# A change to a kernel

A Trainium2 kernel in raw Bass. Each change is traced through the code before it is run; then its result is given, and at the end why.

## The inputs

From the reference program:

~~~python
D_MODEL = 1024
BATCH = 1
SEQ = 256
DEPTH = 2
N_MIXERS = 2
N_A = (DEPTH + 1) // 2
N_B = DEPTH // 2
LRU_WIDTH = D_MODEL
N_LRU_BLOCKS = 4
LRU_BLOCK = LRU_WIDTH // N_LRU_BLOCKS
CONV_WIDTH = 4
LRU_C = 8.0
A_MIN = 0.9
A_MAX = 0.999
HEAD_DIM = 64
N_HEADS = D_MODEL // HEAD_DIM
Q_BLOCK = 128
D_FF = int(math.ceil(8 * D_MODEL / 3 / 256)) * 256
RMS_EPS = 1e-6
DEPTH_2 = 1
MOBA_HEADS = 8
MOBA_HEAD_DIM = 64
MOBA_BLOCK = 256
MOBA_TOPK = 3
MOBA_Q_CHUNK = 64
DIFF_HEADS = 4
DIFF_HEAD_DIM = 64
ATTN_Q_BLOCK = 128
ROPE_THETA = 10000.0
N_GROUPS = 4
EXPERTS_PER_GROUP = 8
N_EXPERTS = N_GROUPS * EXPERTS_PER_GROUP
EXPERT_TOPK = 2
D_EXPERT = 512
NORM_EPS = 1e-6
NEG_INF = -1e30
MOBA_WIDTH = MOBA_HEADS * MOBA_HEAD_DIM
DIFF_QK_WIDTH = DIFF_HEADS * 2 * DIFF_HEAD_DIM
DIFF_V_WIDTH = DIFF_HEADS * 2 * DIFF_HEAD_DIM
_SEGMENTS = (MOBA_WIDTH, MOBA_WIDTH, MOBA_WIDTH, DIFF_QK_WIDTH, DIFF_QK_WIDTH, DIFF_V_WIDTH, D_MODEL, D_MODEL)
IN_WIDTH = sum(_SEGMENTS)
def setup_inputs(seed=0):
    out = dict(first_inputs(seed))
    for name, value in second_inputs(seed + 1).items():
        if name != "x":
            out[name + "_2"] = value
    return out
def setup_inputs(seed=0):
    import zlib
    import numpy as np
    out = dict(_drawn_inputs(seed))
    spreads = {}
    factors = {'lru_gate_b': 8.0,
     'b_ada_2': 3.224,
     'norm1_g_2': 8.0,
     'lambda_q1_2': 8.0,
     'lambda_k1_2': 8.0,
     'lambda_k2_2': 8.0,
     'diff_subln_g_2': 8.0,
     'norm2_g_2': 5.242,
     'b_group_2': 7.684,
     'b_expert_2': 8.0,
     'final_g_2': 2.949}
    for name, (base, spread) in spreads.items():
        noise = np.random.default_rng([zlib.crc32(name.encode()), seed]).standard_normal(out[name].shape)
        drawn = base * np.exp(spread * noise) if base else spread * noise
        out[name] = jnp.asarray(drawn.astype(out[name].dtype))
    for name, factor in factors.items():
        out[name] = (out[name] * factor).astype(out[name].dtype)
    return out
~~~

## The kernel

This version passes the check below. Parts that the changes do not touch are left out, as marked.

~~~python
from contextlib import ExitStack
import numpy as np
import concourse.bass as bass
from concourse import mybir
F32 = mybir.dt.float32
F32R = mybir.dt.float32r
BF16 = mybir.dt.bfloat16
I32 = mybir.dt.int32
ALU = mybir.AluOpType
ACT = mybir.ActivationFunctionType
AX_X = mybir.AxisListType.X
P = 128
SEQ = 256
D = 1024
KC = D // P
TC = SEQ // P
D_FF = 2816
FFN_COLS = 256
FFN_STEPS = D_FF // FFN_COLS
HEADS = 16
HD = 64
N_EXP, N_GRP, GRP = 32, 4, 8
D_EXP = 512
EC = D_EXP // P
SLOTS = 2 * SEQ
SC = SLOTS // P
WIN = 32
# ... lines 28 to 36 left out
C_ID, C_AFTER, C_BEFORE, C_ONES, C_ROT, C_STICK, C_NEG = 0, 128, 256, 384, 512, 640, 1024
# ... lines 38 to 41 left out
R_MIX, R_FFN, R_BIN, R_CW, R_CB, R_GB, R_LAM, R_BOUT, R_FIN1, N_ROWS_A = 0, 16, 32, 48, 80, 88, 104, 112, 120, 128
R_N1, R_N2, R_FIN, R_ADA, R_SUB, N_ROWS_B = 0, 8, 16, 24, 72, 73
UNITS = (["rec0", "rec1", "gates", "gb0", "gb1", "lo0", "lo1"] + [f"ffn0_{i}" for i in range(FFN_STEPS)]
         + ["q0", "q1", "k0", "k1", "v0", "v1", "wo0", "wo1"] + [f"ffn1_{i}" for i in range(FFN_STEPS)]
         + ["qm", "km", "vm", "qd", "kd", "vd", "gm0", "gm1", "gd0", "gd1", "pm", "pd", "out0", "out1"])
RING = [n for n in UNITS if not n.startswith("ffn")]
RING.insert(RING.index("lo1") + 1, "ada")
PLACES = 3
UNIT = 4096
FFN_UNIT = 6144
MATRIX = 4096
EXPERT = 3 * MATRIX
# ... lines 54 to 64 left out
TILE_NO = {n: i for i, n in enumerate(TILES)}
SUMMED = [n for n in UNITS if n[:2] in ("lo", "wo") or n[:3] in ("ffn", "out")]
LAST_TILE = {"rec0": "rec1", "rec1": "rec3", "gb0": "gb1", "gb1": "gb3", "gates": "gate3_1", "q0": "q1", "q1": "q3", "k0": "k1",
             "k1": "k3", "v0": "v1", "v1": "v3", "qm": "qm1", "km": "km1", "vm": "vm1", "qd": "qd1", "kd": "kd1", "vd": "vd1",
# ... lines 69 to 79 stand in the diff
def summed_by(name):
    return SUMMED.index(name) + 1
ADA_UNITS = 24
ADA_GROUP = 2
ADA_EARLY = 4
ADA_FROM = (4, 6, 8, 10, 12, 14, 16, 18, 20, 22, 23)
def program(nc, a, mod_dram, out):
    with ExitStack() as ctx:
# ... lines 88 to 91 left out
        with (nc.sbuf_tensor("parts", [P, EXPERT], F32R) as parts, nc.sbuf_tensor("parts_f", [P, EXPERT], F32R) as parts_f,
              nc.sbuf_tensor("parts_0", [P, UNIT], F32R) as parts_0, nc.sbuf_tensor("parts_1", [P, UNIT], F32R) as parts_1,
              nc.sbuf_tensor("parts_2", [P, UNIT], F32R) as parts_2):
# ... lines 95 to 99 left out
        with nc.sbuf_tensor("big_parts", [P, 2048 + 9728], F32R) as big_parts:
            pass
        with nc.sbuf_tensor("big_half", [P, 2 * (2048 + 9728)], BF16) as big_half:
            pass
        big = sb("big", [P, 2048 + 9728])
        with nc.sbuf_tensor("cst_parts", [P, N_CONST], F32R) as cst_parts:
# ... lines 106 to 108 left out
        with nc.sbuf_tensor("rstd_half", [P, 2 * SEQ], BF16) as count_half:
# ... lines 110 to 119 left out
        ps = ctx.enter_context(nc.psum_tensor("ps", [P, 8, 512], F32))
        ident = cst[:, C_ID:C_ID + P]
        after = cst[:, C_AFTER:C_AFTER + P]
        before = cst[:, C_BEFORE:C_BEFORE + P]
# ... lines 124 to 134 left out
        hT = fm(0)
        WORK = 2048
# ... lines 137 to 153 left out
        qm, km = fm(WORK, 4), fm(WORK + 1024, 4)
        vm = flat(WORK + 2048, 1024).rearrange("p (c f) -> p c f", c=TC)
        gd = fm(WORK + 1024)
        qd, kd = fm(WORK + 3072, 4), fm(WORK + 4096, 4)
        vd = flat(WORK + 5120, 1024).rearrange("p (c f) -> p c f", c=TC)
# ... lines 159 to 163 left out
        ada_place = [wbuf[:, at:at + UNIT // 2].rearrange("p (j f) -> p j f", j=ADA_GROUP) for at in (6 * MATRIX + UNIT, 6 * MATRIX + UNIT + UNIT // 2)]
# ... lines 165 to 193 left out
        row_slot, row_slot_t, row_used = (flat(at, SEQ // WIN * N_EXP) for at in (4608, 4864, 1536))
# ... lines 195 to 197 left out
        HI_AT = (FFN_UNIT, 0)
        X_AT = (MATRIX, FFN_UNIT + MATRIX)
        x_part = [parts_f[:, at:at + KC * SEQ].rearrange("p (k t) -> p k t", k=KC) for at in X_AT]
        merged_part = x_part
        xq_part = [parts_f[:, at:at + KC * SEQ].rearrange("p (k t) -> p k t", k=KC) for at in (FFN_UNIT, FFN_UNIT + KC * SEQ)]
        o_part = [big_parts[:, 0:KC * SEQ].rearrange("p (k t) -> p k t", k=KC), xq_part[0]]
        fh_before = (0, KC + 4)
        qm_part = [region.rearrange("p (k t) -> p k t", k=4) for region in (big_parts[:, WORK:WORK + 1024], parts[:, 2 * MATRIX:2 * MATRIX + 1024])]
        qd_part = [parts[:, at:at + 1024].rearrange("p (k t) -> p k t", k=4) for at in (2 * MATRIX + 1024, 2 * MATRIX + 2048)]
        eps_col = small[:, 396:397]
        def col(row, table=0):
            i = row + (N_ROWS_A if table else 0)
            return cols[:, i:i + 1]
# ... lines 211 to 225 left out
        h_part, h_ready = sem("h_part"), sem("h_ready")
# ... lines 227 to 230 left out
        ffn_g, ffn_gu, ffn_silu, ffn_hid, ffn_hid_hi, ffn_hid_lo = (
            sem(n) for n in ("ffn_g", "ffn_gu", "ffn_silu", "ffn_hid", "ffn_hid_hi", "ffn_hid_lo"))
        fh_hi, fh_lo, fg_hi, fg_lo, fu_hi, fu_lo, fd_hi, fd_lo = (
            sem(n) for n in ("fh_hi", "fh_lo", "fg_hi", "fg_lo", "fu_hi", "fu_lo", "fd_hi", "fd_lo"))
# ... lines 235 to 265 left out
        def unit_view(name):
            at = RING.index(name) % PLACES * UNIT
            v = ring_a[:, at:at + UNIT]
            if name == "gates":
                return v.rearrange("p (g n c d) -> p g n c d", g=2, n=4, c=2)
            if name[:2] in ("lo", "wo", "pm", "pd") or name[:3] == "out":
                return v.rearrange("p (k f) -> p k f", k=4)
# ... lines 273 to 285 stand in the diff
            n = v.shape[1] // 2
            return [v[:, i * n:(i + 1) * n] for i in range(2)]
        def ffn_views(slot):
            v = ring_f[:, slot * FFN_UNIT:(slot + 1) * FFN_UNIT]
            return (v[:, 0:2048].rearrange("p (k f) -> p k f", k=KC), v[:, 2048:4096].rearrange("p (k f) -> p k f", k=KC),
                    v[:, 4096:6144].rearrange("p (k f) -> p k f", k=2))
        def ffn_part(i, k):
            return [parts[:, (2 * i + q) * 2048:(2 * i + q + 1) * 2048].rearrange("p (k f) -> p k f", k=k) for q in range(2)]
        fg_part, fu_part, fd_part, fd_part_last = ffn_part(0, KC), ffn_part(1, KC), ffn_part(2, 2), ffn_part(0, 2)
        def ffn_loads(layer, n):
            return (6, 5)[n % 2] * layer + n // 2 + 1
        def unit_source(name):
# ... lines 298 to 312 left out
            if name == "pm":
                return krows(a["w_proj_moba_2"][0], 0)
            if name == "pd":
                return krows(a["w_proj_diff_2"][0], 0)
            if name in ("q0", "q1", "k0", "k1", "v0", "v1"):
                return columns(a["attn_w_qkv"][0], 2 * "qkv".index(name[0]) + i)
            return columns(a["w_in_2"][0], ["qm", "km", "vm", "qd", "kd", "vd", "gm0", "gm1", "gd0", "gd1"].index(name))
        load_count = {}
        for i, name in enumerate(RING):
            s = i % PLACES
            load_count[name] = (s, 1 + sum(1 for m in load_count if load_count[m][0] == s and m not in ("gates", "ada")))
        def wait_unit(eng, name):
            s, n = load_count[name]
            eng.wait_ge(a_loaded[s], 16 * n)
        def wait_used(eng, name):
            if name == "ada":
                eng.wait_ge(ada_used, ADA_UNITS)
            elif name in SUMMED:
                eng.wait_ge(unit_summed, summed_by(name))
            elif name in GATE_UNITS:
                eng.wait_ge(gate_done, 2 * GATE_UNITS.index(name) + 2)
            else:
                eng.wait_ge(tile_done, TILE_NO[LAST_TILE[name]] + 1)
# ... lines 336 to 348 left out
        def window(start, w):
            at = nc.s_assert_within(start + w * WIN, 0, SLOTS, skip_runtime_bounds_check_because="w * WIN is less than the expert's slots, which end by SLOTS, or w is 0")
            return bass.ds(at, WIN)
# ... lines 352 to 356 left out
        def load_gate_up(eng, s, e, ms=(0, 1)):
            for m, w in enumerate(("w_gate_2", "w_up_2")):
                if m not in ms:
                    continue
                eng.dma_start(gu_place[s][:, m], a[w][0, bass.ds(e, 1)].rearrange("e (p k) f -> p (e k) f", k=KC)).then_inc(gu_loaded[s], 16)
# ... lines 362 to 365 left out
        def _(sp):
            sp.dma_start(xT[:], a["x"].rearrange("p (k t) -> p k t", k=KC)).then_inc(x_in, 16)
            def load_unit(name):
                n = RING.index(name)
                if n >= PLACES:
                    wait_used(sp, RING[n - PLACES])
                s, _ = load_count[name]
                dst = unit_view(name)
                if name == "gates":
                    for g in range(2):
                        for b in range(4):
                            ins = sp.dma_start(dst[:, g, b], a["lru_gate_w"][0, g, b].rearrange("(c p) d -> p c d", p=P))
                            ins.then_inc(gates_in, 16)
                    return
                sp.dma_start(dst, unit_source(name)).then_inc(a_loaded[s], 16)
            def load_ffn(layer, i, slot, free=None):
                g, u, dn = ffn_views(slot)
                if free is not None:
                    sp.wait_ge(fu_lo, free)
# ... lines 385 to 387 left out
                if free is not None:
                    sp.wait_ge(fd_lo, free)
                sp.dma_start(dn, w_out[bass.ds(i * FFN_COLS, FFN_COLS), :].rearrange("(k p) n -> p k n", p=P)).then_inc(fo_loaded[slot], 16)
            def load_ffn_first(layer, i):
                load_ffn(layer, i, i, (FFN_STEPS, FFN_STEPS - 1)[i] if layer else None)
            def load_ffn_rest(layer):
                gu = layer * FFN_STEPS + 1
                with sp.Fori(0, (FFN_STEPS - 3) // 2) as j:
                    for i in range(2):
                        load_ffn(layer, 2 * j + 2 + i, i, 2 * j + gu + i)
                load_ffn(layer, FFN_STEPS - 1, 0, gu + FFN_STEPS - 3)
            for name in ("rec0", "rec1", "gates"):
                load_unit(name)
            load_ffn_first(0, 0)
            load_unit("gb0")
# ... lines 403 to 407 left out
            for name in ("gb1", "lo0", "lo1", "q0", "q1"):
                load_unit(name)
            load_ffn_rest(0)
            load_ffn_first(1, 0)
            for name in ("k0", "k1", "v0", "v1", "wo0", "wo1", "qm"):
                load_unit(name)
            wait_used(sp, "wo1")
            load_ffn_first(1, 1)
            for name in ("km", "vm"):
# ... lines 417 to 426 stand in the diff
            load_gate_up(sp, 2, 2, (0,))
            wait_used(sp, "out1")
            load_gate_up(sp, 1, 1)
            load_down(sp, 1, 1)
            load_gate_up(sp, 2, 2, (1,))
            load_down(sp, 2, 2)
            def load_next(e, s):
                sp.wait_ge(gu_done[0], e + 1 + EXPERT_SLOTS)
                load_gate_up(sp, s, e + EXPERT_SLOTS)
# ... lines 436 to 462 left out
        def _(pool):
# ... lines 464 to 471 left out
            for v, at in enumerate((gain[:, 1], ada[:, 24:32], ada[:, 40:48])):
                pool.dma_start(mod_dram[v].rearrange("(k p) -> p k", p=P), at, allow_slow_non_contiguous=True).then_inc(mod_stored, 16)
# ... lines 474 to 504 left out
        def _(act):
# ... lines 506 to 510 left out
            def norm_square(n):
                for b in range(4):
                    if n:
                        act.wait_ge(x_ready, 4 * (n - 1) + b + 1)
                    elif b == 0:
                        act.wait_ge(x_in, 16)
                    nc.scalar.activation((hT if n else square_0)[:, 2 * b:2 * b + 2], xT[:, 2 * b:2 * b + 2], ACT.Square).then_inc(sq_done, 1)
            def norm_root(n):
                act.wait_ge(sum_done, n + 1)
                link(nc.scalar.activation(rstd[:], ps[:, SUM_BANK[n], 0:SEQ], ACT.Ln, scale=1.0 / D, bias=eps_col))
                nc.scalar.activation(rstd[:], rstd[:], ACT.Exp, scale=-0.5).then_inc(root_done, 1)
            def norm_shift(n, shift):
# ... lines 523 to 528 stand in the diff
            act.dma_start(cols[:], a["columns"]).then_inc(cols_in, 16)
            act.wait_ge(ones_ready, 1)
            act.add_instruction(mybir.InstLoadActFuncSet(name=nc.get_next_instruction_name(), act_func_set_id=EXP_LN_TABLE, ins=[], outs=[]))
            norm_square(0)
# ... lines 533 to 538 left out
            def split_g(slot, loads):
                act.wait_ge(fi_loaded[slot], 32 * loads)
                nc.scalar.activation(fg_part[0], ffn_views(slot)[0], ACT.Copy).then_inc(fg_hi, 1)
            def split_u(slot):
                nc.scalar.activation(fu_part[0], ffn_views(slot)[1], ACT.Copy).then_inc(fu_hi, 1)
            def first_split(layer):
                split_g(0, ffn_loads(layer, 0))
                split_u(0)
            def gelu(i):
                wait_evac(act, f"gb{i}")
                for d in range(2):
                    m = 2 * i + d
                    ins = nc.scalar.activation(gl[:, m], gl[:, m], ACT.Gelu_apprx_tanh, bias=col(R_BIN + m))
                ins.then_inc(gelu_done, 1)
            first_split(0)
            for n in range(4):
                for g in range(2):
                    name = f"gate{n}_{g}"
                    wait_tile(act, name)
                    for d in range(2):
                        m = 2 * n + d
                        dst = (rg, ib)[g][:, m]
                        ins = nc.scalar.activation(dst, bank(name)[:, d * 256:(d + 1) * 256], ACT.Sigmoid, bias=col(R_GB + 8 * g + m))
# ... lines 562 to 577 left out
                act.wait_ge(tanh_kept, hf + 1)
                half = tb[:, HALF * hf:HALF * hf + HALF]
                nc.scalar.activation(half, half, ACT.Sqrt).then_inc(mult_done, 1)
            def hi_half(name, i):
# ... lines 582 to 593 stand in the diff
                hi_half(name, 1)
            def ffn_norm(n, layer):
                norm_square(n)
                norm_root(n)
                for k in range(KC):
                    act.wait_ge(h_part, KC * layer + k + 1)
                    nc.scalar.activation(h_part_of[0][:, k], hT[:, k], ACT.Copy).then_inc(fh_hi, 1)
            def ffn(layer):
                base = layer * FFN_STEPS
                summed = summed_by(f"ffn{layer}_0")
                def step(s, n, loads, next_loads, before=True):
                    if next_loads is not None:
                        act.wait_ge(ffn_g, n + 1)
                        split_g(1 - s, next_loads)
                    else:
                        act.wait_ge(ffn_g, n + 1)
                        act.wait_ge(fo_loaded[s], 16 * loads)
                        nc.scalar.activation(fd_part_last[0], ffn_views(s)[2], ACT.Copy).then_inc(fd_hi, 1)
                        if layer:
                            hi_unit("km")
                    act.wait_ge(ffn_gu, n + 1)
                    nc.scalar.activation(hid[:, s], ps[:, 2 * s, :], ACT.Silu).then_inc(ffn_silu, 1)
# ... lines 616 to 621 stand in the diff
                    if before:
                        act.wait_ge(unit_summed, n - base + summed - 1)
                    nc.scalar.activation(fd_part[0], ffn_views(s)[2], ACT.Copy).then_inc(fd_hi, 1)
                step(0, base, ffn_loads(layer, 0), ffn_loads(layer, 1), before=False)
                with act.Fori(0, (FFN_STEPS - 3) // 2) as j:
                    step(1, 2 * j + base + 1, j + ffn_loads(layer, 1), j + ffn_loads(layer, 2))
                    step(0, 2 * j + base + 2, j + ffn_loads(layer, 2), j + ffn_loads(layer, 3))
                step(1, base + FFN_STEPS - 2, ffn_loads(layer, FFN_STEPS - 2), ffn_loads(layer, FFN_STEPS - 1))
                step(0, base + FFN_STEPS - 1, ffn_loads(layer, FFN_STEPS - 1), None)
# ... lines 631 to 639 left out
            norm_square(2)
            norm_root(2)
            for b in range(4):
                act.wait_ge(h_ready, 2 * KC + 2 * b + 2)
# ... lines 644 to 652 stand in the diff
                    elif i < 4:
                        copy_pair(f"k{t - 4}", kT[:, 2 * t - 8:2 * t - 6])
                    else:
                        copy_pair(f"v{t - 8}", vtok[:, t % 2, (i - 4) * 512:(i - 3) * 512])
# ... lines 657 to 666 left out
            act.add_instruction(mybir.InstLoadActFuncSet(name=nc.get_next_instruction_name(), act_func_set_id=EXP_LN_TABLE, ins=[], outs=[]))
            soft(0)
            for c in range(KC):
                if c + 1 < KC:
# ... lines 671 to 676 stand in the diff
            act.add_instruction(mybir.InstLoadActFuncSet(name=nc.get_next_instruction_name(), act_func_set_id=EXP_LN_TABLE, ins=[], outs=[]))
            norm_square(4)
            norm_root(4)
# ... lines 680 to 688 stand in the diff
            copy_pair("km1", km[:, 2:4])
            hi_unit("qd")
            copy_pair("vm0", vm[:, 0])
            copy_pair("vm1", vm[:, 1])
            hi_unit("kd")
            copy_pair("qd0", qd[:, 0:2])
            copy_pair("qd1", qd[:, 2:4])
            hi_unit("vd")
            copy_pair("kd0", kd[:, 0:2])
            copy_pair("kd1", kd[:, 2:4])
            hi_unit("gm0")
            copy_pair("vd0", vd[:, 0])
            copy_pair("vd1", vd[:, 1])
# ... lines 702 to 709 left out
            def pt_copy(u):
# ... lines 711 to 713 left out
                nc.scalar.activation(ptb[u % 2], ps[:, 2 + u % 2, 0:384], ACT.Copy).then_inc(pt_evac, 1)
            def av_copy(c):
                act.wait_ge(av_done, c + 1)
                nc.scalar.activation((qm_part[0] if c < 4 else qd)[:, c % 4], ps[:, 6 + c % 2, 0:256], ACT.Copy).then_inc(av_evac, 1)
# ... lines 718 to 734 left out
            hi_half("pd", 0)
            act.wait_ge(av_evac, 8)
            nc.scalar.activation(fm(0, 4), qd, ACT.Square).then_inc(osq_done, 1)
            act.add_instruction(mybir.InstLoadActFuncSet(name=nc.get_next_instruction_name(), act_func_set_id=EXP_LN_TABLE, ins=[], outs=[]))
            hi_half("pd", 1)
# ... lines 740 to 743 left out
            for i in range(2):
                act.wait_ge(on_ready, i + 1)
                nc.scalar.activation(qd_part[0][:, 2 * i:2 * i + 2], qd[:, 2 * i:2 * i + 2], ACT.Copy).then_inc(in_hi, 1)
            hi_unit("out0")
            for i in range(4):
                act.wait_ge(merged_ready, i + 1)
                nc.scalar.activation(merged_part[0][:, 2 * i:2 * i + 2], gm[:, 2 * i:2 * i + 2], ACT.Copy).then_inc(in_hi, 1)
            hi_unit("out1")
# ... lines 752 to 772 left out
            for q in range(4):
                nc.scalar.activation(x_tok[:, q // 2, (q % 2) * 512:(q % 2 + 1) * 512], ps[:, q, :], ACT.Copy).then_inc(rows_kept, 1)
# ... lines 775 to 791 left out
            nc.scalar.activation(weight_bc, ps[:, 2, :], ACT.Copy).then_inc(spread_ev, 1)
# ... lines 793 to 819 left out
        def _(dve):
# ... lines 821 to 825 left out
            def norm_scale(n, gains, done=h_part, after=lambda k: None):
                dst = xT if done is x_ready else hT
                dve.wait_ge(root_done, n + 1)
                for k in range(KC):
                    ins = nc.vector.scalar_tensor_tensor(out=dst[:, k], in0=xT[:, k], scalar=gains(k), in1=rstd[:], op0=ALU.mult, op1=ALU.mult)
                    if done is not x_ready or k % 2 == 1:
                        ins.then_inc(done, 1)
                    after(k)
# ... lines 834 to 837 left out
            for k in range(KC):
                nc.vector.tensor_scalar(hT[:, k], xT[:, k], col(R_MIX + k), None, ALU.mult).then_inc(h_ready, 1)
# ... lines 840 to 853 left out
            def subtract(lo, whole, hi, hi_sem, count, done):
                dve.wait_ge(hi_sem, count)
                nc.vector.tensor_tensor(lo, whole, hi.bitcast(F32), ALU.subtract).then_inc(done, 1)
            def split_g(slot, n):
                subtract(fg_part[1], ffn_views(slot)[0], fg_part[0], fg_hi, n + 1, fg_lo)
            def split_u(slot, n):
                subtract(fu_part[1], ffn_views(slot)[1], fu_part[0], fu_hi, n + 1, fu_lo)
            def first_split(layer):
                split_g(0, layer * FFN_STEPS)
                split_u(0, layer * FFN_STEPS)
# ... lines 864 to 872 left out
            def conv(hf):
                ms = range(HALF * hf, HALF * hf + HALF)
                wait_evac(dve, f"rec{2 * hf + 1}")
                for m in ms:
                    ins = nc.vector.tensor_scalar(cv[:, m], rec[:, m, 3:3 + SEQ], col(R_CW + 24 + m), conv_bias[:, m:m + 1], ALU.mult, ALU.add)
                link(ins)
                for j in range(3):
                    for m in ms:
                        ins = nc.vector.scalar_tensor_tensor(out=cv[:, m], in0=rec[:, m, j:j + SEQ], scalar=col(R_CW + 8 * j + m),
# ... lines 882 to 904 left out
            def ada_product(u, j):
                w, at = ada_place[u % 2][:, j], ADA_GROUP * u + j
                if j == 0:
                    dve.wait_ge(ada_loaded[u % 2], 16 * (u // 2 + 1))
                ins = nc.vector.scalar_tensor_tensor(out=w, in0=w, scalar=1.0, in1=c_row, op0=ALU.mult, op1=ALU.mult, accum_out=ada[:, at:at + 1])
# ... lines 910 to 936 left out
            def ffn_norm(n, layer, gains):
                def lower(k):
                    subtract(h_part_of[1][:, k], hT[:, k], h_part_of[0][:, k], fh_hi, fh_before[layer] + k + 1, fh_lo)
                norm_scale(n, gains, after=lambda k: lower(k - 1) if k else None)
                lower(KC - 1)
                nc.vector.nop().then_inc(h_ready, KC)
# ... lines 943 to 946 left out
            for k in range(KC):
                ins = nc.vector.scalar_tensor_tensor(out=xT[:, k], in0=ps[:, 4 + k // 2, (k % 2) * 256:(k % 2 + 1) * 256], scalar=col(R_BOUT + k),
# ... lines 949 to 956 left out
            def lo_half(name, i):
                hi, lo = (halves(v)[i] for v in unit_parts(name))
                subtract(lo, halves(unit_view(name))[i], hi, w_hi, 2 * SPLIT.index(name) + i + 1, w_lo)
            def lo_unit(name):
                lo_half(name, 0)
                lo_half(name, 1)
            def ffn(layer):
                base = layer * FFN_STEPS
                def step(s, n, following=True):
                    if following:
                        split_g(1 - s, n + 1)
                    else:
                        subtract(fd_part_last[1], ffn_views(s)[2], fd_part_last[0], fd_hi, n + 1, fd_lo)
                        if layer:
                            lo_unit("km")
# ... lines 972 to 976 left out
                    nc.vector.tensor_copy(hid_part[s][0], hid[:, s]).then_inc(ffn_hid_hi, 1)
                    subtract(hid_part[s][1], hid[:, s], hid_part[s][0], ffn_hid_hi, n + 1, ffn_hid_lo)
                    if following:
                        split_u(1 - s, n + 1)
# ... lines 981 to 986 stand in the diff
                if layer == 0:
                    for n in range(FFN_STEPS):
                        step(n % 2, n, following=n + 1 < FFN_STEPS)
                    return
                step(0, base)
                with dve.Fori(0, (FFN_STEPS - 3) // 2) as j:
                    step(1, 2 * j + base + 1)
                    step(0, 2 * j + base + 2)
                step(1, base + FFN_STEPS - 2)
                step(0, base + FFN_STEPS - 1, following=False)
# ... lines 997 to 1008 stand in the diff
            def o_copy(c):
                dve.wait_ge(o_done, c + 1)
                link(nc.vector.tensor_copy(o_part[0][:, c], ps[:, 4 + c % 2, 0:256]))
                nc.vector.tensor_tensor(o_part[1][:, c], ps[:, 4 + c % 2, 0:256], o_part[0][:, c].bitcast(F32), ALU.subtract).then_inc(o_evac, 1)
            for c in range(KC):
                soft_plus(c)
                if c >= 2:
                    o_copy(c - 2)
# ... lines 1017 to 1022 stand in the diff
            ffn(1)
            add_residual(f"ffn1_{FFN_STEPS - 1}")
            dve.wait_ge(ada_used, ADA_UNITS)
            link(nc.vector.tensor_tensor(ada[:], ada[:], cols[:, N_ROWS_A + R_ADA:N_ROWS_A + R_ADA + 48], ALU.add))
# ... lines 1027 to 1031 left out
            norm_scale(4, lambda k: col(R_FIN1 + k), x_ready)
# ... lines 1033 to 1039 left out
            norm_scale(5, lambda k: gain[:, 0, k:k + 1])
            for b in range(4):
                subtract(x_part[1][:, 2 * b:2 * b + 2], hT[:, 2 * b:2 * b + 2], x_part[0][:, 2 * b:2 * b + 2], fh_hi, 2 * KC + 4 + b + 1, fh_lo)
            dve.wait_ge(rope_in, 16)
            for i, x in enumerate((qm, km, qd, kd)):
                for d in range(2):
                    r = 2 * i + d
                    if d == 0 and i in (1, 2):
                        lo_unit(("qd", "vd")[i - 1])
# ... lines 1049 to 1060 left out
                if i == 1:
                    lo_unit("kd")
                if i == 3:
                    lo_unit("gm0")
# ... lines 1065 to 1085 left out
            def norm_diff(u):
# ... lines 1087 to 1092 left out
                for q, (lo, hi) in enumerate(((0, 128), (128, 384))):
                    ins = nc.vector.scalar_tensor_tensor(out=pbuf[0][:, lo:hi], in0=pbuf[0][:, lo:hi], scalar=small[:, 314 + q:315 + q],
                                                         in1=pbuf[1][:, lo:hi], op0=ALU.mult, op1=ALU.subtract)
# ... lines 1096 to 1099 left out
            link(nc.vector.tensor_scalar(small[:, 303:304], col(R_SUB, 1), 1.0 - LAM_INIT, None, ALU.mult))
# ... lines 1101 to 1112 left out
            lo_half("pd", 0)
            dve.wait_ge(oroot_done, 1)
            for i in range(2):
                ks = slice(2 * i, 2 * i + 2)
                nc.vector.scalar_tensor_tensor(out=qd[:, ks], in0=qd[:, ks], scalar=small[:, 303:304], in1=fm(0, 4)[:, ks], op0=ALU.mult, op1=ALU.mult).then_inc(on_ready, 1)
            for i in range(2):
                ks = slice(2 * i, 2 * i + 2)
                subtract(qd_part[1][:, ks], qd[:, ks], qd_part[0][:, ks], in_hi, i + 1, in_lo)
            lo_half("pd", 1)
# ... lines 1122 to 1131 left out
            lo_half("out0", 0)
            lo_half("out0", 1)
# ... lines 1134 to 1148 left out
            lo_half("out1", 0)
            lo_half("out1", 1)
            def gated_residual(at, bank0):
                for k in range(KC):
                    ins = nc.vector.scalar_tensor_tensor(out=xT[:, k], in0=ps[:, bank0 + k // 2, (k % 2) * 256:(k % 2 + 1) * 256],
                                                         scalar=ada[:, at + k:at + k + 1], in1=xT[:, k], op0=ALU.mult, op1=ALU.add)
                    if k % 2 == 1:
                        ins.then_inc(x_ready, 1)
            wait_used(dve, "out1")
# ... lines 1158 to 1213 left out
            at = ps[:, 5, :]
            link(V.tensor_tensor_scan(sm(32, 32), cst[:, C_ONES:C_ONES + 32], at[:, 64:96], 0.0, ALU.mult, ALU.add))
            link(V.tensor_tensor(sm(START, 32), sm(32, 32), at[:, 64:96], ALU.subtract))
            places = by_chunk(320, N_EXP)
            link(V.tensor_tensor(places, at[:, 0:64].rearrange("p (c n) -> p c n", c=TC), sm(START, 32).unsqueeze(1).to_broadcast([P, TC, N_EXP]), ALU.add))
# ... lines 1219 to 1262 left out
            def rest_of_window(q, count, at):
                dve.wait_ge(hidT_pe[q], count + 1)
                V.tensor_copy(hidT, ps[:, 1, 0:P]).then_inc(hidT_ev[q], 1)
                for i in range(2):
                    ins = V.scalar_tensor_tensor(out=(comb, comb_t)[i][q], in0=slot_bc[:, i * SEQ:(i + 1) * SEQ], scalar=row_slot[:, bass.ds(at, 1)],
# ... lines 1268 to 1273 left out
            def dve_window(q, count, at):
                dve.wait_ge(silu_done[q], count + 1)
                V.tensor_tensor(hidE, silE, ps[:, 0, P:2 * P], ALU.mult).then_inc(hid_done[q], 1)
                rest_of_window(q, count, at)
# ... lines 1278 to 1283 left out
            with dve.If(n_more > 0), dve.Fori(0, n_more) as w:
                dve_window(1, w, nc.s_assert_within((w + 1) * N_EXP, 0, SEQ // WIN * N_EXP - 1, skip_runtime_bounds_check_because="w + 1 is less than the windows of a whole sequence"))
                dve.wait_ge(more_done, w + 1)
            rest_of_window(0, 0, 0)
            with dve.Fori(1, N_EXP) as e:
                n_more, before_more = more_windows(dve, e)
                with dve.If(n_more > 0), dve.Fori(0, n_more) as w:
                    dve_window(1, before_more + w, nc.s_assert_within(e + (w + 1) * N_EXP, 0, SEQ // WIN * N_EXP - 1, skip_runtime_bounds_check_because="w + 1 is less than the windows of a whole sequence"))
                    dve.wait_ge(more_done, before_more + w + 1)
                dve_window(0, e, e)
            def add_rows(c, hf):
                at = x_tok[:, c, hf * 512:(hf + 1) * 512]
                V.tensor_tensor(at, ps[:, 4 + 2 * c + hf, :], at, ALU.add).then_inc(fin_add, 1)
# ... lines 1297 to 1308 left out
            for c in range(TC):
                dve.wait_ge(fin_rstd, c + 1)
                dve.wait_ge(fin_add, 2 * TC)
                for hf in range(2):
                    at = (slice(None), c, slice(hf * 512, (hf + 1) * 512))
                    V.scalar_tensor_tensor(out=otok[at], in0=x_tok[at], scalar=small[:, 294 + c:295 + c], in1=final_row[:, hf], op0=ALU.mult, op1=ALU.mult).then_inc(fin_ev, 1)
        @block.tensor
        def _(pe):
            mm = nc.tensor.matmul
            def norm_sums(n):
                for k in range(KC):
                    if k % 2 == 0:
                        pe.wait_ge(sq_done, 4 * n + k // 2 + 1)
                    ins = mm(ps[:, SUM_BANK[n], 0:SEQ], ones, (hT if n else square_0)[:, k], start=(k == 0), stop=(k == KC - 1))
# ... lines 1323 to 1328 left out
            def wait_rows(i, k):
                pe.wait_ge(h_ready, KC * i + k + 1)
            def product_pair(name, w, m, kn, rhs, norm=None):
                b = start_tile(name)
                for d in range(2):
                    for k in range(kn):
                        if norm is not None and d == 0:
# ... lines 1336 to 1345 stand in the diff
                ins.then_inc(tile_done, 1)
            def token_major_parts(name, w, x, c):
                b = start_tile(name)
                for k in range(KC):
# ... lines 1350 to 1357 left out
            def accumulate(w, kn, k_first, rhs, first, last):
                for k in range(kn):
                    r = rhs(k_first + k)
                    for f in range(KC):
                        ins = mm(ps[:, 4 + f // 2, (f % 2) * 256:(f % 2 + 1) * 256], w[:, k, f * P:(f + 1) * P], r,
                                 start=(first and k == 0 and f % 2 == 0), stop=(last and k == kn - 1), skip_group_check=True)
# ... lines 1364 to 1366 left out
            def wide(nm, u, h):
                product_pair(f"{nm}{2 * u + h}", unit_view(f"{nm}{u}"), 2 * h, KC, hT, 0 if (nm, u, h) == ("rec", 0, 0) else None)
            def gates(hf):
                pe.wait_ge(conv_done, hf + 1)
                w = unit_view("gates")
# ... lines 1372 to 1391 left out
            for u in range(2):
                wait_unit(pe, f"lo{u}")
                for k in range(4):
                    pe.wait_ge(y_done, 4 * u + k + 1)
                    ins = accumulate(unit_view(f"lo{u}")[:, k:k + 1], 1, 4 * u + k, lambda k: gl[:, k], u == 0 and k == 0, u == 1 and k == 3)
                ins.then_inc(unit_summed, 1)
            def ffn(layer):
                base = layer * FFN_STEPS
                def half(w, b, wait_rows):
                    for d in range(2):
                        for k in range(KC):
                            if wait_rows and d == 0:
                                pe.wait_ge(fh_lo, fh_before[layer] + k + 1)
# ... lines 1405 to 1408 left out
                def gate_up(slot, step, wait_rows=False):
                    pe.wait_ge(fg_lo, step + 1)
                    half(fg_part, 2 * slot, wait_rows).then_inc(ffn_g, 1)
                    pe.wait_ge(fu_lo, step + 1)
                    half(fu_part, 2 * slot + 1, False).then_inc(ffn_gu, 1)
# ... lines 1414 to 1422 left out
                with pe.Fori(0, (FFN_STEPS - 3) // 2) as j:
# ... lines 1424 to 1427 left out
                gate_up(0, base + FFN_STEPS - 1)
                down(1, base + FFN_STEPS - 2)
                down(0, base + FFN_STEPS - 1, last=True)
            norm_sums(1)
            ffn(0)
# ... lines 1433 to 1442 stand in the diff
                    product_pair_parts(f"{nm}{2 * u + h}", unit_parts(f"{nm}{u}"), 2 * h, KC, xq_part)
            for u in range(2):
                wait_parts(f"v{u}")
                for c in range(TC):
                    token_major_parts(f"v{2 * u + c}", unit_parts(f"v{u}"), xq_part, c)
# ... lines 1448 to 1450 left out
            def scores(c):
# ... lines 1452 to 1457 left out
                for lo, hi, ks, q0 in ((0, 256, 0, 0), (256, 384, P, P)):
                    for h in range(2):
                        rows = slice(h * HD, (h + 1) * HD)
                        ins = mm(z_banks(c)[:, h, lo:hi], kT[rows, c, ks:ks + P], qT[rows, c, q0:], start=False, stop=False, skip_group_check=True)
                ins.then_inc(z_done, 1)
            def suffix(c):
                pe.wait_ge(sp_done, c + 1)
                for h in range(2):
                    mm(z_banks(c)[:, h], after, sk[c % 4][:, h], start=False, stop=False, skip_group_check=True)
# ... lines 1467 to 1487 left out
            for u in range(2):
                wait_parts(f"wo{u}")
                for k in range(4):
                    pe.wait_ge(o_evac, KC if k == 0 and u == 0 else 4 * u + k + 1)
                    for i, (px, pw) in enumerate(PART_PAIRS):
                        ins = accumulate(unit_parts(f"wo{u}")[pw][:, k:k + 1], 1, 4 * u + k, lambda k: o_part[px][:, k],
                                         u == 0 and k == 0 and i == 0, u == 1 and k == 3 and i == 2)
                ins.then_inc(unit_summed, 1)
            norm_sums(3)
            ffn(1)
            pe.wait_ge(const_in, 32)
# ... lines 1499 to 1515 stand in the diff
                    b = start_tile(f"rot{r + d}")
                    for kk in range(2):
                        ins = mm(b[:, kk * 256:(kk + 1) * 256], rot, x[:, 2 * d + kk], start=True, stop=True)
# ... lines 1519 to 1525 stand in the diff
            second_product("vm", 0)
            rotate("km", km, 2)
            second_product("vm", 1)
            for h in range(2):
                second_product("qd", h)
            second_product("kd", 0)
            rotate("qd", qd, 4)
            second_product("kd", 1)
            second_product("vd", 0)
            rotate("kd", kd, 6)
            second_product("vd", 1)
            def pair_scores(c):
                q, k, c4 = (qm, km, c) if c < 4 else (qd, kd, c - 4)
# ... lines 1539 to 1546 left out
            def gate_tile(c):
# ... lines 1548 to 1552 left out
                w = unit_parts(name)
                for d in range(2):
                    m = 2 * (c % 2) + d
                    for k in range(KC):
                        for i, (px, pw) in enumerate(PART_PAIRS):
                            ins = mm(ps[:, c % 2, d * 256:(d + 1) * 256], w[pw][:, k, m * P:(m + 1) * P], x_part[px][:, k],
# ... lines 1559 to 1568 left out
            def pair_values(c):
# ... lines 1570 to 1573 left out
                if c < 4:
                    pe.wait_ge(pt_evac, 2 * c + 2)
                    for lo, kb in ((0, 0), (128, 1)):
                        for h in range(2):
                            ins = mm(b[h * HD:(h + 1) * HD, lo:256], vm[:, kb, (2 * c + h) * HD:(2 * c + h + 1) * HD], ptb[h][:, 256 * kb:256 + 128 * kb],
                                     start=(kb == 0), stop=(kb == 1), skip_group_check=True)
                else:
                    pe.wait_ge(pt_evac, c + 5)
                    pt = ptb[c % 2]
                    mm(b[:, 0:256], vd[:, 0, (c - 4) * P:(c - 3) * P], pt[:, 0:256], start=True, stop=False, skip_group_check=True)
                    ins = mm(b[:, 128:256], vd[:, 1, (c - 4) * P:(c - 3) * P], pt[:, 256:384], start=False, stop=True, skip_group_check=True)
# ... lines 1585 to 1602 left out
            wait_parts("pm")
            pe.wait_ge(av_evac, 4)
            pe.wait_ge(in_lo, 4)
            product_pair_parts("ym0", unit_parts("pm"), 0, 4, qm_part)
# ... lines 1607 to 1610 left out
            for i in range(1, 4):
                product_pair_parts(f"ym{i}", unit_parts("pm"), 2 * i, 4, qm_part)
            wait_parts("pd")
            pe.wait_ge(in_lo, 4 + 2)
            for i in range(4):
# ... lines 1616 to 1618 left out
                product_pair_parts(f"yd{i}", unit_parts("pd"), 2 * i, 4, qd_part)
            for u in range(2):
                wait_parts(f"out{u}")
                pe.wait_ge(in_lo, 6 + 2 * u + 2)
                for i, (px, pw) in enumerate(PART_PAIRS):
                    ins = accumulate(unit_parts(f"out{u}")[pw], 4, 4 * u, lambda k: merged_part[px][:, k], u == 0 and i == 0, u == 1 and i == 2)
# ... lines 1625 to 1642 left out
            at, m0, m1 = ps[:, 5, :], mask_half[:, 0:N_EXP], mask_half[:, N_EXP:]
            mm(at[:, 0:64], before_half, mask_half, start=True, stop=False, skip_group_check=True)
            mm(at[:, 32:64], ones_half, m0, start=False, stop=True, skip_group_check=True)
            mm(at[:, 64:96], ones_half, m0, start=False, stop=False, skip_group_check=True)
            mm(at[:, 64:96], ones_half, m1, start=False, stop=True, skip_group_check=True).then_inc(pos_done, 1)
# ... lines 1648 to 1664 left out
            def gate_up_product(k, rows, s):
                for r in range(TILES_OF_ROWS):
                    at = ps[r * WIN:(r + 1) * WIN, 0, 0:2 * P].rearrange("p (m f) -> p m f", m=2)
                    ins = mm(at, rows, gu_place[s][:, :, k, r * P:(r + 1) * P], start=(k == 0), stop=(k == KC - 1))
# ... lines 1669 to 1689 left out
            def pe_window(q, count, s, loads, between):
                x = xw_more if q else xw[s]
                pe.wait_ge(xw_ready[q], count + (1 if q else 0))
                if loads is not None:
                    pe.wait_ge(gu_loaded[s], 32 * loads)
                for k in range(KC):
                    if loads is None and k * LAST_PARTS % KC == 0:
# ... lines 1697 to 1701 left out
            def down_part(q, count, s, loads, hidden):
                pe.wait_ge(hid_done[q], count + 1)
                nc.tensor.transpose(ps[:, 1, 0:P], hidden, ident).then_inc(hidT_pe[q], 1)
                pe.wait_ge(d_loaded[s], 16 * (N_EXP // EXPERT_SLOTS + 1 if loads is None else loads))
# ... lines 1706 to 1816 left out
~~~

## The check

Each version is built for the chip and then run in the instruction-level simulator with its race detector on. The run must end, and the outputs must be finite and agree with the reference within bounds. A version can fail by a data race, a semaphore race, a deadlock, NaN or inf, wrong values, a read of memory that it has not written, or a refusal by the build. The simulator fills memory that was never written with NaN and refuses most reads of bytes that still belong to an earlier tile.

## Change 1, to the kernel above

~~~diff
--- before.py
+++ after.py
@@ -69,11 +69,11 @@
              "pm": "ym3", "pd": "yd3"}
 GATE_UNITS = ["gm0", "gm1", "gd0", "gd1"]
 PAIRS = 8
-SPLIT_AFTER = {"q1": f"ffn0_{FFN_STEPS - 1}", "k0": f"ffn0_{FFN_STEPS - 1}", "k1": f"ffn0_{FFN_STEPS - 1}",
+SPLIT_AFTER = {"q1": f"ffn0_{FFN_STEPS - 1}", "k0": f"ffn0_{FFN_STEPS - 1}", "k1": "q0",
                "v0": "q1", "v1": "k0", "wo0": "k1", "wo1": "v1"}
 PAIR_HALVES = {0: ("gm1", 0), 1: ("gm1", 1), 2: ("gd0", 0), 3: ("gd0", 1), 4: ("gd1", 0), 5: ("gd1", 1), 6: ("pm", 0), 7: ("pm", 1)}
-SPLIT_1 = ["q1", "k0", "k1", "v0", "v1", "wo0", "wo1"]
-SPLIT_2 = ["km", "vm", "qd", "kd", "vd", "gm0", "gm1", "gd0", "gd1", "pm", "pd", "out0", "out1"]
+SPLIT_1 = ["q0", "q1", "k0", "k1", "v0", "v1", "wo0", "wo1"]
+SPLIT_2 = ["km", "vm", "qm", "qd", "kd", "vd", "gm0", "gm1", "gd0", "gd1", "pm", "pd", "out0", "out1"]
 SPLIT = SPLIT_1 + SPLIT_2
 def pair_of(u):
     return u // 2 if u < PAIRS else u - PAIRS // 2
@@ -273,13 +273,15 @@
             return v.rearrange("p (k f) -> p k f", k=KC)
         def unit_parts(name):
             k, lo = 4 if name[0] in "pow" else KC, (parts_0, parts_1, parts_2)[RING.index(name) % PLACES]
-            if name in SPLIT_2:
-                at = HI_AT[SPLIT_2.index(name) % 2]
+            if name == "qm":
+                hi = parts[:, UNIT:2 * UNIT]
+            elif name in SPLIT_2:
+                at = HI_AT[(SPLIT_2.index(name) - (name not in ("km", "vm"))) % 2]
                 hi = parts_f[:, at:at + UNIT]
             elif name == "wo1":
                 hi = parts_f[:, EXPERT - UNIT:EXPERT]
             else:
-                at = SPLIT_1.index(name) % 3 * UNIT
+                at = (SPLIT_1.index(name) + 1) % 3 * UNIT
                 hi = parts[:, at:at + UNIT]
             return [region.rearrange("p (k f) -> p k f", k=k) for region in (hi, lo)]
         def halves(v):
@@ -417,10 +419,11 @@
                 load_unit(name)
             load_ffn_rest(1)
             wait_used(sp, f"ffn1_{FFN_STEPS - 1}")
-            load_gate_up(sp, 0, 0)
             sp.wait_ge(h_ready, 4 * KC)
             sp.dma_start(rope, a["rope"]).then_inc(rope_in, 16)
-            for name in RING[RING.index("qd"):]:
+            load_unit("qd")
+            load_gate_up(sp, 0, 0)
+            for name in RING[RING.index("kd"):]:
                 load_unit(name)
             wait_used(sp, "pd")
             load_down(sp, 0, 0)
@@ -523,6 +526,9 @@
                 for k in range(KC):
                     act.wait_ge(h_part, KC * (n - 3) + k + 1)
                     nc.scalar.activation(hT[:, k], hT[:, k], ACT.Identity, bias=ada[:, shift + k:shift + k + 1]).then_inc(h_ready, 1)
+                if k % 2 == 1:
+                    act.wait_ge(h_ready, KC * (n - 1) + k + 1)
+                    nc.scalar.activation(x_part[0][:, k - 1:k + 1], hT[:, k - 1:k + 1], ACT.Copy).then_inc(fh_hi, 1)
             def copy_pair(name, dst, func=ACT.Copy, scale=1.0):
                 wait_tile(act, name)
                 nc.scalar.activation(dst, bank(name), func, scale=scale).then_inc(evac_sem(name), 1)
@@ -582,12 +588,16 @@
                 n = SPLIT.index(name)
                 if i == 0:
                     wait_unit(act, name)
-                    if name in SPLIT_1:
+                    if name == "q0":
+                        act.wait_ge(ffn_gu, FFN_STEPS)
+                    elif name == "qm":
+                        act.wait_ge(ffn_gu, 2 * FFN_STEPS)
+                    elif name in SPLIT_1:
                         wait_used(act, SPLIT_AFTER[name])
-                    elif SPLIT_2.index(name) < 2:
-                        act.wait_ge(fu_lo, 2 * FFN_STEPS - 1 + SPLIT_2.index(name))
+                    elif name in ("km", "vm"):
+                        act.wait_ge(fu_lo, 2 * FFN_STEPS - 1 + ("km", "vm").index(name))
                     else:
-                        wait_used(act, SPLIT[n - 2])
+                        wait_used(act, SPLIT[n - 3] if name in ("qd", "kd") else SPLIT[n - 2])
                 nc.scalar.activation(halves(unit_parts(name)[0])[i], halves(unit_view(name))[i], ACT.Copy).then_inc(w_hi, 1)
             def hi_unit(name):
                 hi_half(name, 0)
@@ -616,6 +626,9 @@
                     if next_loads is None:
                         if layer:
                             hi_unit("vm")
+                            hi_unit("qm")
+                        else:
+                            hi_unit("q0")
                         return
                     split_u(1 - s)
                     act.wait_ge(fo_loaded[s], 16 * loads)
@@ -644,9 +657,6 @@
                 nc.scalar.activation(xq_part[0][:, 2 * b:2 * b + 2], hT[:, 2 * b:2 * b + 2], ACT.Copy).then_inc(fh_hi, 1)
             for i, name in enumerate(("q1", "k0", "k1", "v0", "v1", "wo0")):
                 hi_unit(name)
-                if name == "wo0":
-                    wait_used(act, "v0")
-                    split_g(0, ffn_loads(1, 0))
                 for t in range(2 * i, 2 * i + 2):
                     if i < 2:
                         copy_pair(f"q{t}", qT[:, 2 * t:2 * t + 2], scale=SCALE)
@@ -671,6 +681,8 @@
                     soft(c + 1)
                 weights(c)
             hi_unit("wo1")
+            split_g(0, ffn_loads(1, 0))
+            wait_used(act, "wo0")
             split_u(0)
             ffn_norm(3, 1)
             ffn(1)
@@ -680,9 +692,6 @@
             norm_square(5)
             norm_root(5)
             norm_shift(5, 0)
-            act.wait_ge(h_ready, 5 * KC)
-            for b in range(4):
-                nc.scalar.activation(x_part[0][:, 2 * b:2 * b + 2], hT[:, 2 * b:2 * b + 2], ACT.Copy).then_inc(fh_hi, 1)
             copy_pair("qm0", qm[:, 0:2])
             copy_pair("qm1", qm[:, 2:4])
             copy_pair("km0", km[:, 0:2])
@@ -981,6 +990,9 @@
                         subtract(fd_part[1], ffn_views(s)[2], fd_part[0], fd_hi, n + 1, fd_lo)
                     elif layer:
                         lo_unit("vm")
+                        lo_unit("qm")
+                    else:
+                        lo_unit("q0")
                     if layer == 0:
                         for u in range(ADA_FROM[n], ADA_FROM[n + 1] if following else ADA_UNITS - 1):
                             ada_unit(u)
@@ -997,12 +1009,12 @@
             ffn_norm(1, 0, lambda k: col(R_FFN + k))
             ffn(0)
             add_residual(f"ffn0_{FFN_STEPS - 1}")
-            norm_scale(2, lambda k: col(R_MIX + KC + k), h_ready)
-            for b in range(4):
+            def query_low(b):
                 subtract(xq_part[1][:, 2 * b:2 * b + 2], hT[:, 2 * b:2 * b + 2], xq_part[0][:, 2 * b:2 * b + 2], fh_hi, KC + b + 1, fh_lo)
+            norm_scale(2, lambda k: col(R_MIX + KC + k), h_ready, after=lambda k: query_low(k // 2 - 1) if k % 2 and k > 1 else None)
+            query_low(3)
             for name in ("q1", "k0", "k1", "v0", "v1", "wo0"):
                 lo_unit(name)
-            split_g(0, FFN_STEPS)
             def soft_plus(c):
                 dve.wait_ge(soft_done, c + 1)
                 nc.vector.scalar_tensor_tensor(out=sk[c % 4], in0=z_banks(c), scalar=0.0, in1=sk[c % 4], op0=ALU.max, op1=ALU.add).then_inc(sp_done, 1)
@@ -1017,6 +1029,7 @@
             o_copy(KC - 2)
             o_copy(KC - 1)
             lo_unit("wo1")
+            split_g(0, FFN_STEPS)
             split_u(0, FFN_STEPS)
             add_residual("wo1")
             ffn_norm(3, 1, lambda k: col(R_FFN + KC + k))
@@ -1336,10 +1349,12 @@
                             wait_rows(norm, k)
                         ins = mm(b[:, d * 256:(d + 1) * 256], w[:, k, (m + d) * P:(m + d + 1) * P], rhs[:, k], start=(k == 0), stop=(k == kn - 1))
                 ins.then_inc(tile_done, 1)
-            def product_pair_parts(name, w, m, kn, rhs):
+            def product_pair_parts(name, w, m, kn, rhs, low=None):
                 b = start_tile(name)
                 for d in range(2):
                     for k in range(kn):
+                        if low is not None and d == 0 and k % 2 == 0:
+                            pe.wait_ge(fh_lo, low + k // 2 + 1)
                         for i, (px, pw) in enumerate(PART_PAIRS):
                             ins = mm(b[:, d * 256:(d + 1) * 256], w[pw][:, k, (m + d) * P:(m + d + 1) * P], rhs[px][:, k],
                                      start=(k == 0 and i == 0), stop=(k == kn - 1 and i == 2))
@@ -1433,10 +1448,9 @@
             norm_sums(2)
             def wait_parts(name):
                 pe.wait_ge(w_lo, 2 * SPLIT.index(name) + 2)
-            wait_unit(pe, "q0")
+            wait_parts("q0")
             for h in range(2):
-                product_pair(f"q{h}", unit_view("q0"), 2 * h, KC, hT, 2 if h == 0 else None)
-            pe.wait_ge(fh_lo, KC + 4)
+                product_pair_parts(f"q{h}", unit_parts("q0"), 2 * h, KC, xq_part, KC if h == 0 else None)
             for nm, u in (("q", 1), ("k", 0), ("k", 1)):
                 wait_parts(f"{nm}{u}")
                 for h in range(2):
@@ -1499,17 +1513,12 @@
             norm_sums(4)
             norm_sums(5)
             def second_product(nm, h):
-                if nm == "qm":
-                    if h == 0:
-                        wait_unit(pe, nm)
-                    product_pair(f"{nm}{h}", unit_view(nm), 2 * h, KC, hT, 4 if h == 0 else None)
-                    return
                 if h == 0:
                     wait_parts(nm)
                 if nm[0] == "v":
                     token_major_parts(f"{nm}{h}", unit_parts(nm), x_part, h)
                 else:
-                    product_pair_parts(f"{nm}{h}", unit_parts(nm), 2 * h, KC, x_part)
+                    product_pair_parts(f"{nm}{h}", unit_parts(nm), 2 * h, KC, x_part, 2 * KC + 4 if (nm, h) == ("qm", 0) else None)
             def rotate(nm, x, r):
                 for d in range(2):
                     wait_evac(pe, f"{nm}{d}")
@@ -1519,7 +1528,6 @@
                     ins.then_inc(tile_done, 1)
             for h in range(2):
                 second_product("qm", h)
-            pe.wait_ge(fh_lo, 2 * KC + 4 + 4)
             second_product("km", 0)
             rotate("qm", qm, 0)
             second_product("km", 1)
~~~

### Trace

1. The diff in order.
 - Tables: `q0` joins `SPLIT_1`, `qm` joins `SPLIT_2` after `vm`, and `SPLIT_AFTER["k1"]` becomes `"q0"`.
 - `unit_parts`: `qm` high half at `parts[:, 4096:8192]`; `SPLIT_1` places shift.
 - SP: `load_unit("qd")` comes ahead of `load_gate_up(sp, 0, 0)`.
 - ACT `norm_shift`: new `if k % 2 == 1` block (waits `h_ready`, writes `x_part[0]`, increments `fh_hi`).
 - ACT `hi_half`: new waits for `q0` and `qm`, and a new index for `qd`, `kd`.
 - ACT `ffn`: adds `hi_unit("qm")` and `hi_unit("q0")`.
 - ACT: `split_g(0, ...)` for layer 1 moves after `hi_unit("wo1")`, with a wait on `wo0` before `split_u`.
 - ACT: the four-copy loop into `x_part[0]` after `norm_shift(5, 0)` is removed.
 - DVE: `lo_unit` for `qm` and `q0`; `query_low` interleaved in `norm_scale(2, ...)`; `split_g(0, FFN_STEPS)` moved.
 - PE: `product_pair_parts` gains `low` and its `fh_lo` waits; `q0` and `qm` use the parts.

2. Do the `SPLIT` counters keep order? ACT issues `q0` at the end of `ffn(0)`, then `q1`, `k0`, `k1`, `v0`, `v1`, `wo0`, `wo1`, then in `ffn(1)` `km`, `vm`, `qm`, then `qd`. DVE has the same order for `w_lo`. `q0` is index 0, so DVE waits for `w_hi` 1 and 2 and PE for `w_lo` 2. `qm` is index 10, so PE waits for 22. The order of `SPLIT` and the order of issue agree.

3. Are the high halves free when written? In `parts`, `q0` is at (0+1)%3 = 1, columns 4096 to 8191, which is `fu_part`. Its wait `ffn_gu >= 11` follows every layer 0 use of `fu_part` by PE. `q1` goes to 8192 and `k0` to 0, after `ffn0_10`. `k1` goes to 4096 after `q0`'s last tile `q1`. `v0` goes to 8192 after unit `q1`, `v1` to 0 after `k0`, and `wo0` to 4096 after `k1`. These close by their waits. The low half of `q0` is `parts_2` (ring index 8). What else occupies that memory during layer 0 stands partly in left-out lines, so nothing is concluded there.

4. Does layer 1's first split overwrite a live unit? `fg_part` is `parts[0:4096]`, last held by `v1`. `hi_unit("wo1")` begins with `wait_used(act, "v1")`, ahead of `split_g`. `fu_part` is held by `wo0`, and `wait_used(act, "wo0")` precedes `split_u`. PE can sum `wo0` without either split, and SP needs neither for `wo1`. This closes.

5. SP: `load_unit("qd")` is ring index 19 and waits for index 16, `qm`, through tile `qm1`. Only then is `load_gate_up(sp, 0, 0)` issued, so a load over `parts` cannot meet `qm`'s high half. `rope` waits `h_ready >= 32`, reached after norms 0 to 3. This closes so long as tile `qm1` completes.

6. `query_low`: at k = 3, 5, 7 it handles b = 0, 1, 2, and b = 3 follows. For b = 0 it needs `fh_hi >= 9`. ACT's copy for b = 0 waits `h_ready >= 18`, which DVE gave at k = 1. For b = 2, at k = 7, it needs `h_ready >= 22`, given at k = 5. No cycle. PE's `low = 8` waits for `fh_lo` 9, 10, 11, 12 at k = 0, 2, 4, 6, matching the four increments.

7. `norm_shift` is next. The lines are
 `for k in range(KC):` at one indentation, with the `h_part` wait and the Identity activation one level deeper, and then
 `if k % 2 == 1:` at the indentation of the `for`. Is the block inside the loop? It is not: its body stands at the depth of the loop's body and the `if` itself at the depth of the `for`. It therefore runs once, after the loop, with k = 7. Python accepts this, since `k` keeps its last value. For n = 5 it waits `h_ready >= 8*4 + 8 = 40` and copies `x_part[0][:, 6:8]`, with one `fh_hi` increment.

8. Does anything else supply the other three copies? The old loop `for b in range(4): ... x_part[0][:, 2 * b:2 * b + 2]` is removed. The printed ACT stream goes from `norm_shift(5, 0)` straight to `copy_pair("qm0", qm[:, 0:2])`. So `x_part[0][:, 0:6]` receives no copy of the new `hT`.

9. Counts of `fh_hi`: `ffn_norm(1, 0)` gives 8, the `xq_part[0]` copies give 4, and `ffn_norm(3, 1)` gives 8, total 20. This agrees with `fh_before = (0, KC + 4)`, whose second layer starts at 12 and ends at 20. `norm_shift(5, 0)` adds one: 21.

10. DVE after `norm_scale(5, ...)` runs `subtract(x_part[1]..., fh_hi, 2 * KC + 4 + b + 1, fh_lo)`, with thresholds 21, 22, 23, 24. For b = 0 the wait passes at 21. It reads `x_part[0][:, 0:2]`, that is `parts_f` columns from 4096, which no copy in this phase filled. Is that memory never written? The waits of `km` and `vm` on `fu_lo` indicate that `parts_f` lies over the FFN ring, whose slot 0 holds down weights at 4096 to 6143. On that placement the bytes are finite and stale; the declarations that fix it are left out. Then `fh_lo` is 21, and for b = 1 DVE waits for 22.

11. Could ACT still raise `fh_hi` to 22? ACT's next instruction is `copy_pair("qm0", ...)`, whose `wait_tile` needs PE's `qm0`. PE runs `product_pair_parts("qm0", ..., low = 2 * KC + 4)`: at d = 0, k = 0 it waits `fh_lo >= 21` and passes, and at k = 2 it waits `fh_lo >= 22`. DVE cannot give 22 before `fh_hi` is 22. ACT cannot pass `qm0` before PE finishes. The cycle is ACT on PE, PE on DVE, DVE on ACT. Any later `norm_shift` call stands behind the blocked ACT instruction, so it cannot break it. SP waits on `qm` too and provides none of these increments.

12. The remaining new lines: `qm`'s high half waits `ffn_gu >= 22`, so `fu_part` is done; `fd_part_last` is in `parts[0:4096]` and does not overlap. With `qm` at index 2 of `SPLIT_2`, `qd` gives (3-1)%2 = 0 and waits for `SPLIT[8]`, `km`, whose place it reuses. `kd` gives 1 and waits for `vm`; `gm0` gives 0 and waits for `qd`. These close.

13. Ranking: the missing copies stop the kernel on every schedule at `qm0`, through `fh_hi` stuck at 21 against 22. The stale read of step 10 comes just before but is, on the placement the waits indicate, finite, and its result never reaches an output. A hidden overlap of `parts_2` is only possible. The forecast is a deadlock.

Verdict before the run: it deadlocks (chance of passing: 2 in 100).

### Result

The version read memory that it had not written, or went out of bounds.

~~~text
RuntimeError: Attempt to read data for sbuf tensor parts_f (id: 7) accessed memory that's potentially conflicting with
  - wbuf (line 89, 
~~~

## Trying a fix

Steps 7, 8 and 10 name the fault. The refused `parts_f` read is likely `x_part[0][:, 0:2]`, still under `wbuf`; the message is cut. The copy belongs inside the loop, limited to n = 5, because a likely left-out norm 6 call had no copies before the change.

~~~diff
--- before.py
+++ after.py
@@ -527,7 +527,7 @@
                     act.wait_ge(h_part, KC * (n - 3) + k + 1)
                     nc.scalar.activation(hT[:, k], hT[:, k], ACT.Identity, bias=ada[:, shift + k:shift + k + 1]).then_inc(h_ready, 1)
-                if k % 2 == 1:
-                    act.wait_ge(h_ready, KC * (n - 1) + k + 1)
-                    nc.scalar.activation(x_part[0][:, k - 1:k + 1], hT[:, k - 1:k + 1], ACT.Copy).then_inc(fh_hi, 1)
+                    if n == 5 and k % 2 == 1:
+                        act.wait_ge(h_ready, KC * (n - 1) + k + 1)
+                        nc.scalar.activation(x_part[0][:, k - 1:k + 1], hT[:, k - 1:k + 1], ACT.Copy).then_inc(fh_hi, 1)
             def copy_pair(name, dst, func=ACT.Copy, scale=1.0):
                 wait_tile(act, name)
~~~

At k = 1, 3, 5, 7 the waits are `h_ready` 34, 36, 38, 40, each supplied by the preceding Identity. Four copies cover `x_part[0]` and raise `fh_hi` from 20 to 24, matching DVE and PE. The guard leaves any norm 6 call without copies, as before. The remaining risk is a hidden fault in left-out users of `h_ready` or in the aliases of `parts_2`; it seems small. Chance of passing: 88 in 100.

The patched version passed the check.

The run confirms that moving the block inside the loop, with the guard, passes the check; the patched version was not run on a chip. It cures the fault: each subtract now waits for its own copy, and the interleaving that the change sought is kept. The guard `n == 5` rests on a guess at left-out lines about a norm 6 call, so its need is not proven.

## Why change 1 failed

The deciding rule is the check's: it refuses most reads of bytes that still belong to an earlier tile, whether their values are finite or not, and the read of `parts_f` here is one of these. Before the change the four copies brought `fh_hi` to 21, 22, 23 and 24, so each subtract followed the copy of its own columns.

A chip would be harmed, by the code (not run): the low part is formed from stale bytes, and the next subtract waits for 22, which never comes.

The trace in hindsight. Steps 7 to 9 found the cause, and step 11 traced a cycle that would follow. Step 13 went wrong with "The stale read of step 10 comes just before but is, on the placement the waits indicate, finite". It let finite values excuse the read, though the check refuses it whatever the values.

Step 10 already had the wait satisfied at 21 and down weights of FFN slot 0 at 4096 to 6143 as the last contents. Those weights are loaded through `ffn_views`, not through `parts_f`, so by the order of the code the refusal comes at b = 0. The message names `parts_f` and `wbuf` but is cut before it names columns, and the lines that place the FFN ring are left out, so the exact read is inferred from the printed code. The wait for 22 belongs to b = 1, the next subtract. By step 13's own order of "comes just before", the forecast should have been a refused read of bytes that another tensor still holds, not a deadlock.

Step 12 is also wrong where it says "`gm0` gives 0 and waits for `qd`". `gm0` is at index 6 of `SPLIT_2`, so it gives (6-1)%2 = 1 and waits for `SPLIT[12]`, `kd`; it is `vd` that gives 0 and waits for `qd`. Each still waits for the unit whose place it reuses, so this slip does not change the outcome.

The patched version does not have the cycle: its four increments reach 21 to 24.

To carry over. When a change moves or drops some of a producer's writes and a consumer's first threshold is still met, check whether that first read touches bytes never written or last written under another tensor's name, and rank the checker's refusal there ahead of a deadlock at the next threshold.
